# A change to a kernel

A Trainium2 kernel in Tile for eight cores. Each change is traced through the code before it is run; then its result is given, and at the end why.

## The inputs

From the reference program:

~~~python
D_MODEL = 1024
BATCH = 1
SEQ = 256
DEPTH = 1
D_RNN = 1024
RG_BLOCKS = 4
RG_BW = D_RNN // RG_BLOCKS
CONV_W = 4
RG_C = 8.0
N_HEADS = 16
N_KV = 4
HEAD_DIM = 64
HPG = N_HEADS // N_KV
CMP_LEN = 32
CMP_STRIDE = 16
CMP_HID = 256
SEL_LEN = 64
SEL_TOPN = 16
WINDOW = 512
Q_BLK = 64
D_FF = -(-8 * D_MODEL // (3 * 256)) * 256
EPS = 1e-6
FORCE_SCORE = 1e6
Q_W = N_HEADS * HEAD_DIM
KV_W = N_KV * HEAD_DIM
IN_SPLITS = (D_RNN, D_RNN, Q_W, KV_W, KV_W, KV_W, KV_W, KV_W, KV_W, 3 * N_HEADS, 2 * D_MODEL)
D_IN = sum(IN_SPLITS)
kernel_name = "hawk_nsa_parallel_gated_hybrid"
_drawn_inputs = setup_float32
def setup_float32(seed: int = 0) -> dict:
    key = jax.random.key(0)
    ks = jax.random.split(key, 32)
    f32 = jnp.float32
    L = DEPTH
    def nrm(k, shape, fan_in):
        return jax.random.normal(k, shape, f32) * (fan_in ** -0.5)
    a0 = jax.random.uniform(ks[8], (L, D_RNN), f32, 0.9, 0.999)
    return {
        "x": jax.random.normal(ks[0], (BATCH, SEQ, D_MODEL), f32),
        "norm1": 1.0 + 0.02 * jax.random.normal(ks[1], (L, D_MODEL), f32),
        "w_in": nrm(ks[2], (L, D_MODEL, D_IN), D_MODEL),
        "conv_w": nrm(ks[3], (L, CONV_W, D_RNN), CONV_W),
        "conv_b": 0.01 * jax.random.normal(ks[4], (L, D_RNN), f32),
        "rg_wa": nrm(ks[5], (L, RG_BLOCKS, RG_BW, RG_BW), RG_BW),
        "rg_ba": 0.01 * jax.random.normal(ks[6], (L, D_RNN), f32),
        "rg_wi": nrm(ks[7], (L, RG_BLOCKS, RG_BW, RG_BW), RG_BW),
        "rg_bi": 0.01 * jax.random.normal(ks[9], (L, D_RNN), f32),
        "rg_lambda": jnp.log(a0) - jnp.log1p(-a0),
        "q_norm": 1.0 + 0.02 * jax.random.normal(ks[10], (L, HEAD_DIM), f32),
        "k_norm": 1.0 + 0.02 * jax.random.normal(ks[11], (L, 3, HEAD_DIM), f32),
        "cmp_pos_k": 0.02 * jax.random.normal(ks[12], (L, CMP_LEN, HEAD_DIM), f32),
        "cmp_pos_v": 0.02 * jax.random.normal(ks[13], (L, CMP_LEN, HEAD_DIM), f32),
        "cmp_k_w1": nrm(ks[14], (L, CMP_LEN * HEAD_DIM, CMP_HID), CMP_LEN * HEAD_DIM),
        "cmp_k_w2": nrm(ks[15], (L, CMP_HID, HEAD_DIM), CMP_HID),
        "cmp_v_w1": nrm(ks[16], (L, CMP_LEN * HEAD_DIM, CMP_HID), CMP_LEN * HEAD_DIM),
        "cmp_v_w2": nrm(ks[17], (L, CMP_HID, HEAD_DIM), CMP_HID),
        "w_rg_out": nrm(ks[18], (L, D_RNN, D_MODEL), D_RNN),
        "w_nsa_out": nrm(ks[19], (L, Q_W, D_MODEL), Q_W),
        "w_o": nrm(ks[20], (L, D_MODEL, D_MODEL), D_MODEL),
        "norm2": 1.0 + 0.02 * jax.random.normal(ks[21], (L, D_MODEL), f32),
        "w_gate": nrm(ks[22], (L, D_MODEL, D_FF), D_MODEL),
        "w_up": nrm(ks[23], (L, D_MODEL, D_FF), D_MODEL),
        "w_down": nrm(ks[24], (L, D_FF, D_MODEL), D_FF),
    }
def setup_float32(seed=0):
    import zlib
    import numpy as np
    out = dict(_drawn_inputs(seed))
    spreads = {}
    factors = {'norm1': 6.776,
     'conv_b': 7.174,
     'rg_ba': 38.505,
     'rg_bi': 34.521,
     'q_norm': 8.0,
     'k_norm': 8.0,
     'cmp_pos_k': 41.208,
     'cmp_pos_v': 64.0,
     'norm2': 13.037}
    for name, (base, spread) in spreads.items():
        noise = np.random.default_rng([zlib.crc32(name.encode()), seed]).standard_normal(out[name].shape)
        drawn = base * np.exp(spread * noise) if base else spread * noise
        out[name] = __import__('jax').numpy.asarray(drawn.astype(out[name].dtype))
    for name, factor in factors.items():
        out[name] = (out[name] * factor).astype(out[name].dtype)
    return out
def setup_inputs():
    return {k: jnp.asarray(v).astype(jnp.bfloat16) for k, v in setup_float32(0).items()}
~~~

## The kernel

This version passes the check below. Parts that the changes do not touch are left out, as marked.

~~~python
import contextlib
import concourse.bass as bass
from concourse import mybir
from concourse.masks import make_identity
F32 = mybir.dt.float32
BF = mybir.dt.bfloat16
ALU = mybir.AluOpType
ACTF = mybir.ActivationFunctionType
AX = mybir.AxisListType
C8 = ("core_a", "core_b", "hbm")
C4 = ("core_a", "core_b")
GROUPS = [list(range(8))]
# ... lines 13 to 27 left out
def kernel(tc, ins, outs):
    nc = tc.nc
    V, S, G, T, SP = nc.vector, nc.scalar, nc.gpsimd, nc.tensor, nc.sync
    x, w_in, out = ins["x"], ins["w_in"][0], outs[0]
    with (
        tc.sbuf_pool(name="cst", bufs=1) as cst,
# ... lines 34 to 41 left out
    ):
# ... lines 43 to 48 left out
        prow1 = cst.tile([8, 128], BF, name="prow1")
        prowA = cst.tile([12, 128], BF, name="prowA")
        prowB = cst.tile([36, 128], BF, name="prowB")
        prow2 = cst.tile([8, 128], BF, name="prow2")
        lamc = cst.tile([128, 1], BF, name="lamc")
        SP.dma_start(out=xin[:, 0], in_=x[0, 0:128])
        S.dma_start(out=xin[:, 1], in_=x[0, 128:256])
        S.dma_start(out=prow1[:], in_=ins["norm1"][0].rearrange("(k p) -> k p", p=128))
        S.dma_start(out=lamc[:], in_=ins["rg_lambda"][0].rearrange("(p o) -> p o", o=1))
        sp_pid = SP.snap(SP.partition_id())
        sp_grp = SP.snap(sp_pid // 2)
        ident = cst.tile([128, 128], BF, name="ident")
        make_identity(nc, ident[:])
        one1 = cst.tile([128, 2], F32, name="one1")
        V.memset(one1[:], 1.0)
        V.memset(prowB[:], 0.0)
        ones = cst.tile([128, 128], BF, name="ones")
        V.memset(ones[:], 1.0)
        wz = cst.tile([128, 512], BF, name="wz")
        V.memset(wz[:], 0.0)
        def preload(func, after, name):
            d = cst.tile([128, 1], F32, name=name)
            S.activation(out=d[:], in_=after, func=func, scale=0.0, bias=1.0)
# ... lines 72 to 75 left out
        preload(ACTF.Softplus, one1[:, 0:1], "dm0")
        for dst, src in ((prowA[0:8, :], ins["conv_w"][0].rearrange("w (h p) -> (w h) p", p=128)),
# ... lines 78 to 82 left out
            G.dma_start(out=dst, in_=src)
        wi = w_in.rearrange("(k p) n -> p k n", p=128)
        w_q = wts.tile([128, 8, 128], BF, name="w_q")
        w_nat = wts.tile([128, 8, 304], BF, name="w_nat")
        w_rx = wts.tile([128, 8, 256], BF, name="w_rx")
        w_ry = wts.tile([128, 8, 128], BF, name="w_ry")
        w_kv = wts.tile([128, 8, 3, 64], BF, name="w_kv")
        w_mg = wts.tile([128, 8, 2, 128], BF, name="w_mg")
        KV0 = 3072
        w_c1 = wts.tile([128, 2, 16, 256], BF, name="w_c1")
        w_c2 = wts.tile([128, 2, 2, 64], BF, name="w_c2")
        w_a = wts.tile([128, 2, 2, 128], BF, name="w_a")
        w_ro = wts.tile([128, 1024], BF, name="w_ro")
        w_no = wts.tile([128, 1024], BF, name="w_no")
        SP.dma_start(out=w_q[:], in_=wi[:, :, bass.ds(sp_pid * 128 + 2048, 128)])
        SP.dma_start(out=w_rx[:], in_=wi[:, :, bass.ds(sp_grp * 256, 256)])
        SP.dma_start(out=w_a[:, 0], in_=ins["rg_wa"][0, 0].rearrange("(k p) n -> p k n", p=128))
        SP.dma_start(out=w_a[:, 1], in_=ins["rg_wi"][0, 0].rearrange("(k p) n -> p k n", p=128))
        for dst, src in ((0, 2), (1, 4), (2, 3), (3, 5)):
            SP.dma_start(out=w_nat[:, :, dst * 64:(dst + 1) * 64],
                         in_=wi[:, :, bass.ds(sp_grp * 64 + (KV0 + src * 256), 64)])
        SP.dma_start(out=w_nat[:, :, 256:304], in_=wi[:, :, 4608:4656])
        for m in range(2):
            SP.dma_start(out=w_kv[:, :, m, :], in_=wi[:, :, bass.ds(sp_grp * 64 + (KV0 + m * 256), 64)])
        SP.dma_start(out=w_c1[:, 0], in_=ins["cmp_k_w1"][0].rearrange("(j p) h -> p j h", p=128))
        SP.dma_start(out=w_c2[:, 0], in_=ins["cmp_k_w2"][0].rearrange("(j p) h -> p j h", p=128))
# ... lines 109 to 118 stand in the diff
        w_o = wts.tile([128, 8, 1024], BF, name="w_o")
        SP.dma_start(out=w_o[:, 0:4], in_=ins["w_o"][0, 0:512].rearrange("(k p) n -> p k n", p=128))
        SP.dma_start(out=w_o[:, 4:8], in_=ins["w_o"][0, 512:1024].rearrange("(k p) n -> p k n", p=128))
        w_g = wts.tile([128, 8, 352], BF, name="w_g")
        SP.dma_start(out=w_g[:], in_=ins["w_gate"][0].rearrange("(k p) n -> p k n", p=128))
        w_u = wts.tile([128, 8, 352], BF, name="w_u")
        SP.dma_start(out=w_u[:], in_=ins["w_up"][0].rearrange("(k p) n -> p k n", p=128))
        w_d = wts.tile([128, 3, 1024], BF, name="w_d")
        SP.dma_start(out=w_d[:, 0:2, :], in_=ins["w_down"][0, 0:256].rearrange("(k p) n -> p k n", p=128))
        SP.dma_start(out=w_d[0:96, 2, :], in_=ins["w_down"][0, 256:352])
        mhalf = cst.tile([128, 8], F32, name="mhalf")
        V.memset(mhalf[:], -0.5)
        qz = act.tile([128, 4, 256], BF, name="qz")
        V.memset(qz[:], 0.0)
        perm = cst.tile([128, 128], BF, name="perm")
        V.tensor_copy(perm[:, 0:64], ident[:, 64:128])
        V.tensor_copy(perm[:, 64:128], ident[:, 0:64])
        bones = cst.tile([128, 2], BF, name="bones")
        V.memset(bones[:], 0.0)
        V.memset(bones[0:64, 0:1], 1.0)
        V.memset(bones[64:128, 1:2], 1.0)
        mask = cst.tile([128, 128], BF, name="mask")
# ... lines 141 to 145 left out
        cb = ps([128, 512], name="cb", tag="c")
        warm(4)
        par1 = cst.tile([128, 8], F32, name="par1")
        ssx = act.tile([128, 2], F32, name="ssx")
        sq = tmp.tile([128, 1024], BF, name="sq")
        S.activation(out=sq[:], in_=xin[:, 0, :], func=ACTF.Square, accum_out=ssx[:, 0:1])
        pTs = [ps([128, 2, 256], BF, name="pT", tag=t) for t in "sssr"]
        def x_trans(i):
            for k in range(8):
                T.transpose(pTs[k // 2][:, k % 2, i * 128:(i + 1) * 128], xin[:, i, k * 128:(k + 1) * 128], ident[:])
        def pT(k):
            return pTs[k // 2][:, k % 2, :]
        x_trans(0)
        pps1 = ps([128, 8], BF, name="pps1")
        T.transpose(pps1[:], prow1[:], ident[0:8, 0:8])
        x_trans(1)
        sq = tmp.tile([128, 1024], BF, name="sq")
        V.tensor_tensor_reduce(out=sq[:], in0=xin[:, 1, :], in1=xin[:, 1, :], scale=1.0, scalar=0.0,
                               op0=ALU.mult, op1=ALU.add, accum_out=ssx[:, 1:2])
        V.tensor_copy(par1[:], pps1[:])
        V.tensor_scalar(out=ssx[:], in0=ssx[:], scalar1=1.0 / 1024, scalar2=1e-6, op0=ALU.mult, op1=ALU.add)
        rsx = act.tile([128, 2], F32, name="rsx")
        G.tensor_tensor(out=rsx[:], in0=ssx[:], in1=mhalf[:, 0:2], op=ALU.pow)
# ... lines 169 to 182 stand in the diff
        pq = ps([128, 256], name="pq")
        for a in range(4):
# ... lines 185 to 196 stand in the diff
        parB = cst.tile([128, 36], F32, name="parB")
        gk = cst.tile([128, 2], F32, name="gk")
        hb = cst.tile([128, 2], F32, name="hb")
# ... lines 200 to 212 stand in the diff
        def params_a():
            T.matmul(pA, lhsT=prowA[:], rhs=ident[0:12, 0:12], start=True, stop=True)
            V.tensor_copy(parA[:], pA)
            V.tensor_scalar(out=sp4[:, 0:1], in0=sp[:], scalar1=4.0, scalar2=None, op0=ALU.mult)
            V.tensor_scalar(out=sp4[:, 1:2], in0=sp[:], scalar1=-4.0, scalar2=None, op0=ALU.mult)
            V.tensor_scalar(out=hb[:], in0=parA[:, 10:12], scalar1=0.5, scalar2=None, op0=ALU.mult)
# ... lines 219 to 233 stand in the diff
            S.copy(Rb[:], pR)
        qsq = act.tile([128, 256], BF, name="qsq")
        def q_ev():
            V.tensor_copy(qz[0:64, 0, :], pq[0:64, :])
            V.tensor_copy(qz[64:128, 3, :], pq[64:128, :])
        rq = act.tile([128, 2, 2], F32, name="rq")
        rq0 = act.tile([128, 4], F32, name="rq0")
        def q_swap():
            pqs = ps([128, 256], name="pqs")
            T.matmul(pqs[:], lhsT=perm[:], rhs=qz[:, 0, :], start=True, stop=False)
            T.matmul(pqs[:], lhsT=perm[:], rhs=qz[:, 3, :], start=False, stop=True)
            V.tensor_copy(qz[64:128, 1, :], pqs[64:128, :])
            S.copy(qz[0:64, 2, :], pqs[0:64, :])
        def q_rms():
            prq = ps([128, 4], name="prq")
            for i in range(2):
                T.matmul(prq[:, 2 * i:2 * i + 2], lhsT=qsq[:, i * 128:(i + 1) * 128], rhs=bones[:], start=True, stop=True)
            for i in range(2):
                V.tensor_scalar(out=rq0[:, 2 * i:2 * i + 2], in0=prq[:, 2 * i:2 * i + 2], scalar1=1.0 / 64,
                                scalar2=eqk[:, i:i + 1], op0=ALU.mult, op1=ALU.add)
        kT = act.tile([128, 256], BF, name="kT")
        vN = act.tile([128, 2, 128], BF, name="vN")
        gth = act.tile([128, 2, 48], F32, name="gth")
        ssk = act.tile([128, 4], F32, name="ssk")
        rk = act.tile([128, 4], F32, name="rk")
        gt = act.tile([128, 2, 3, 2], F32, name="gt")
        pns = []
# ... lines 261 to 269 stand in the diff
            kk = tmp.tile([128, 128], F32, name="kk")
            V.tensor_copy(kk[:], p[:, 0:128])
            for a in range(2):
                sk = tmp.tile([128, 64], BF, name="sk")
                V.tensor_tensor_reduce(out=sk[:], in0=kk[:, a * 64:(a + 1) * 64], in1=kk[:, a * 64:(a + 1) * 64], scale=1.0, scalar=0.0,
                                       op0=ALU.mult, op1=ALU.add, accum_out=ssk[:, 2 * i + a:2 * i + a + 1])
            kks.append(kk)
            V.tensor_scalar(out=ssk[:, 2 * i:2 * i + 2], in0=ssk[:, 2 * i:2 * i + 2], scalar1=1.0 / 64,
                            scalar2=eqk[:, i:i + 1], op0=ALU.mult, op1=ALU.add)
            V.tensor_scalar(out=vN[:, i, :], in0=p[:, 128:256], scalar1=rsx[:, i:i + 1], scalar2=None, op0=ALU.mult)
        def nat_g(i):
            S.activation(out=gth[:, i, :], in_=pns[i][:, 256:304], func=ACTF.Tanh, scale=hrs[:, i:i + 1])
        kks = []
        kns = []
        def k_norm(i):
            kn = tmp.tile([128, 128], BF, name="kn")
            for a in range(2):
                V.tensor_scalar(out=kn[:, a * 64:(a + 1) * 64], in0=kks[i][:, a * 64:(a + 1) * 64],
                                scalar1=rk[:, 2 * i + a:2 * i + a + 1], scalar2=None, op0=ALU.mult)
            kns.append(kn)
        def k_trans():
            pk = ps([128, 256], BF, name="pk", tag="s")
            for i in range(2):
                T.transpose(pk[:, i * 128:(i + 1) * 128], kns[i][:], ident[:])
            V.tensor_scalar(out=kT[:], in0=pk[:], scalar1=gk[:, 0:1], scalar2=None, op0=ALU.mult)
        def gates():
            for i in range(2):
                V.tensor_scalar(out=gt[:, i], in0=gth[:, i, :].rearrange("p (b h) -> p b h", b=3)[:, :, bass.ds(v_pid * 2, 2)],
                                scalar1=0.5, scalar2=0.5, op0=ALU.mult, op1=ALU.add)
# ... lines 299 to 307 left out
        def scores():
            s0 = ps([128, 4, 128], name="s0", tag="s")
            sps.append(s0)
            for c in range(4):
                T.matmul(s0[:, c, :], lhsT=qz[:, c, 0:128], rhs=kT[:, 0:128], start=True, stop=False)
                T.matmul(s0[:, c, :], lhsT=ident[:], rhs=mask[:], start=False, stop=True)
            for h in range(2):
                s = ps([128, 2, 256], name="s1", tag="s")
                sps.append(s)
                for a in range(2):
                    T.matmul(s[:, a, :], lhsT=qz[:, 2 * h + a, 128:256], rhs=kT[:], start=True, stop=False)
                    T.matmul(s[:, a, 128:256], lhsT=ident[:], rhs=mask[:], start=False, stop=True)
        def smax(i, h):
            V.reduce_max(out=mx[:, i, 2 * h:2 * h + (4 if i == 0 else 2)], in_=sps[i + h][:], axis=AX.X)
            for g in ((0, 1) if i == 0 else (h,)):
                V.tensor_scalar(out=nb[:, i, 2 * g:2 * g + 2], in0=mx[:, i, 2 * g:2 * g + 2], scalar1=rq[:, i, g:g + 1],
                                scalar2=-1.0, op0=ALU.mult, op1=ALU.mult)
        def sexp(i, h):
            for a in range(2):
# ... lines 327 to 329 left out
                S.activation(out=dst, in_=src, func=ACTF.Exp, scale=rq[:, i, h:h + 1], bias=nb[:, i, c:c + 1],
                             accum_out=sums[:, i, c:c + 1])
        def pscale(i, h):
# ... lines 333 to 335 left out
            V.tensor_tensor(out=rs[:, i, c0:c1].rearrange("p (h a) -> p h a", a=2), in0=rs[:, i, c0:c1].rearrange("p (h a) -> p h a", a=2),
                            in1=gt[:, i, 1:3, hs_[0]:hs_[-1] + 1].rearrange("p a h -> p h a"), op=ALU.mult)
# ... lines 338 to 340 left out
        def ptrans(i, h):
            if i == 0:
                pt0 = ps([128, 4, 128], BF, name="pt0", tag="s")
                for c in range(4):
                    T.transpose(pt0[:, c, :], P0[:, c, :], ident[:])
                V.tensor_copy(PT0[:], pt0[:])
            else:
                pt1 = ps([128, 2, 2, 128], BF, name="pt1", tag="s")
                for a in range(2):
                    for b in range(2):
                        T.transpose(pt1[:, a, b, :], P1[:, 2 * h + a, b * 128:(b + 1) * 128], ident[:])
# ... lines 352 to 364 left out
        def rg_x(hf):
            p = projT(lambda k: w_rx[:, k, hf * 128:(hf + 1) * 128], "prx", tag="ar"[hf])
            rxs.append(p)
        def rg_zx(hf):
            p = rxs[hf]
            V.tensor_tensor(out=zx[:, hf, 3:259], in0=p[:], in1=Rb[:], op=ALU.mult)
        def rg_conv(hf):
            pc = ps([128, 256], name="pc", tag="ra"[hf])
            for j in range(4):
                T.matmul(pc[:], lhsT=cdiag[:, 2 * j + hf, :], rhs=zx[:, hf, j:j + 256], start=(j == 0), stop=(j == 3))
            V.tensor_scalar(out=xr[:, hf, :], in0=pc[:], scalar1=parA[:, 8 + hf:9 + hf], scalar2=None, op0=ALU.add)
        def rg_gate(m):
# ... lines 377 to 379 left out
            S.activation(out=thg[:, m, :], in_=p[:], func=ACTF.Tanh, scale=0.5, bias=hb[:, m:m + 1])
        def rg_a1():
            S.activation(out=av[:], in_=thg[:, 0, :], func=ACTF.Exp, scale=sp4[:, 1:2], bias=sp4[:, 1:2])
            S.activation(out=tl[:], in_=thg[:, 0, :], func=ACTF.Tanh, scale=sp4[:, 0:1], bias=sp4[:, 0:1])
        def rg_a2():
            V.tensor_tensor(out=a2[:], in0=av[:], in1=av[:], op=ALU.mult)
        def rg_a3():
            V.scalar_tensor_tensor(out=m2[:], in0=a2[:], scalar=1.0, in1=tl[:], op0=ALU.add, op1=ALU.mult)
        def rg_ui():
            V.scalar_tensor_tensor(out=u[:], in0=thg[:, 1, :], scalar=1.0,
                                   in1=xr[:, bass.ds(v_half, 1), :].rearrange("p o t -> p (o t)"), op0=ALU.add, op1=ALU.mult)
        def rg_sqrt():
            S.activation(out=m2[:], in_=m2[:], func=ACTF.Sqrt)
            preload(ACTF.Exp, m2[:, 1:2], "dm2")
        def rg_scan():
            V.memset(m2[:, 0:1], 1.0)
            V.tensor_tensor(out=u[:], in0=u[:], in1=m2[:], op=ALU.mult)
            V.tensor_tensor_scan(out=hs[:], data0=av[:], data1=u[:], initial=0.0, op0=ALU.mult, op1=ALU.add)
        SQC = 0.044715 ** 0.5
        GC = 0.7978845608028654
        def rg_y():
            p = projT(lambda k: w_ry[:, k, :], "pry", tag="r")
            V.tensor_tensor(out=zy[:], in0=p[:], in1=Rb[:], op=ALU.mult)
            S.activation(out=y2[:], in_=zy[:], func=ACTF.Square, scale=SQC)
            V.scalar_tensor_tensor(out=y2[:], in0=y2[:], scalar=1.0, in1=zy[:], op0=ALU.add, op1=ALU.mult)
        def rg_y2():
            S.activation(out=y2[:], in_=y2[:], func=ACTF.Tanh, scale=GC)
            V.scalar_tensor_tensor(out=zy[:], in0=y2[:], scalar=1.0, in1=zy[:], op0=ALU.add, op1=ALU.mult)
        def rg_u():
            V.scalar_tensor_tensor(out=ua[:], in0=zy[:], scalar=0.25, in1=hs[:], op0=ALU.mult, op1=ALU.mult)
        def out_proj(w, act_in, dst, tags):
            for n2 in range(4):
                p = ps([128, 2, 256], name="po", tag=tags[n2])
                for n in range(2):
                    T.matmul(p[:, n, :], lhsT=w[:, (2 * n2 + n) * 128:(2 * n2 + n + 1) * 128], rhs=act_in, start=True, stop=True)
                if n2 % 2 == 0:
                    V.tensor_copy(dst[:, 2 * n2:2 * n2 + 2, :], p[:])
                else:
                    S.copy(dst[:, 2 * n2:2 * n2 + 2, :], p[:])
        ya = act.tile([128, 8, 256], BF, name="ya")
# ... lines 420 to 433 stand in the diff
        st4 = act.tile([128, 4], F32, name="st4")
        st5 = act.tile([128, 4], F32, name="st5")
        def strided(ap, hf):
            a0 = ap[:, hf:hf + 1]
            return bass.AP(a0.tensor, a0.offset, [list(a0.ap[0]), [2, 16], [16, 15]])
        cps = []
        def cmp_z(m):
            p = projT(lambda k: w_kv[:, k, m:m + 2].rearrange("p a b -> p (a b)"), "pkc")
            cps.append(p)
        def cmp_blk(m):
# ... lines 444 to 462 stand in the diff
        def cmp_w2(m):
            for c in range(2):
                T.matmul(pc2[0:15, m, :], lhsT=hidb[:, m, c, :], rhs=w_c2[:, m, c, :], start=(c == 0), stop=(c == 1))
# ... lines 466 to 497 stand in the diff
                T.matmul(pct[:, c, :], lhsT=pcn[:, c, :], rhs=ident[:], start=True, stop=True)
            V.tensor_copy(pcT[0:16], pct[:])
        oT = act.tile([128, 256], BF, name="oT")
        ovs = []
        def pv_main():
            po = ps([128, 2, 128], name="pov")
            ovs.append(po)
            for h in range(2):
                r = slice(64 * h, 64 * h + 64)
                for a in range(2):
                    T.matmul(po[r, 0, :], lhsT=vN[:, 0, a * 64:(a + 1) * 64], rhs=PT0[:, 2 * h + a, :], start=(a == 0), stop=False)
                T.matmul(po[r, 0, :], lhsT=vc[:], rhs=pcT[:, h, :], start=False, stop=True)
                for a in range(2):
                    for b in range(2):
                        T.matmul(po[r, 1, :], lhsT=vN[:, b, a * 64:(a + 1) * 64], rhs=PT1[:, 2 * h + a, b, :],
                                 start=(a == 0 and b == 0), stop=False)
                T.matmul(po[r, 1, :], lhsT=vc[:], rhs=pcT[:, 2 + h, :], start=False, stop=True)
            V.tensor_copy(oT[:], po[:].rearrange("p a b -> p (a b)"))
        mgz = act.tile([128, 2, 256], F32, name="mgz")
        mgt = act.tile([128, 2, 256], BF, name="mgt")
        mg_r = act.tile([128, 8, 2, 32], BF, name="mg_r")
        def mg(m):
            p = projT(lambda k: w_mg[:, k, m, :], "pmg")
            V.tensor_tensor(out=mgz[:, m, :], in0=p[:], in1=Rb[:], op=ALU.mult)
            S.activation(out=mgt[:, m, :], in_=mgz[:, m, :], func=ACTF.Tanh, scale=0.5)
        h2r = act.tile([128, 8, 8, 32], BF, name="h2r")
        Rn = act.tile([128, 8, 32], F32, name="Rn")
        x1c = act.tile([128, 8, 32], BF, name="x1c")
        yd_r = [act.tile([128, 8, 128], BF, name=f"yd_r{i}") for i in range(2)]
        fr = [act.tile([128, 8, 128], BF, name=f"fr{i}") for i in range(2)]
        dsts = [ya_r, mg_r, yb_r, h2r, Rn, x1c, *yd_r, *fr]
        cc = stack.enter_context(tc.collective(replica_groups=GROUPS, shared_outs=[d[:] for d in dsts], sems=len(dsts)))
        def xchg(dst, src, **pat):
# ... lines 531 to 617 stand in the diff
        rg_u()
        pscale(0, 0)
        ptrans(0, 0)
        pscale(1, 0)
# ... lines 622 to 640 stand in the diff
        order.enter_context(tc.manual_schedule(engines={mybir.EngineType.PE}))
        def sum8(src, tag):
            p = ps([128, 256], name="psum8", tag=tag)
# ... lines 644 to 650 stand in the diff
        p = sum8(ya_r, "a")
        V.scalar_tensor_tensor(out=t1[:], in0=mg_r[:, :, 0, :], scalar=1.0, in1=p[:].rearrange("p (a b) -> p a b", a=8),
                               op0=ALU.add, op1=ALU.mult)
        px1 = ps([128, 8, 32], name="px1", tag="s")
        warm(5)
        p = sum8(yb_r, "a")
        V.scalar_tensor_tensor(out=t2[:], in0=mg_r[:, :, 1, :], scalar=1.0, in1=p[:].rearrange("p (a b) -> p a b", a=8),
                               op0=ALU.add, op1=ALU.mult)
        V.tensor_tensor(out=tT[:], in0=t1[:], in1=t2[:], op=ALU.add)
        warm(3)
        for n in range(8):
            T.matmul(px1[:, n, :], lhsT=xown[:, n * 128:(n + 1) * 128], rhs=ident2[:], start=True, stop=False)
            for k in range(8):
                T.matmul(px1[:, n, :], lhsT=w_o[:, k, n * 128:(n + 1) * 128], rhs=tT[:, k, :], start=False, stop=(k == 7))
        warm(4)
        h2 = act.tile([128, 8, 32], BF, name="h2")
        V.tensor_tensor(out=h2[:], in0=px1[:], in1=g2h[:].unsqueeze(2).to_broadcast([128, 8, 32]), op=ALU.mult)
        xchg(h2r, h2[:], repeat="R p k t -> S p k R t")
        x1q = act.tile([128, 8, 32], BF, name="x1q")
        S.activation(out=x1q[:], in_=px1[:], func=ACTF.Square, scale=0.5)
# ... lines 671 to 675 left out
        V.tensor_scalar(out=r2[:, 0, :], in0=pn2[:], scalar1=1.0 / 1024, scalar2=1e-6, op0=ALU.mult, op1=ALU.add)
        S.activation(out=r2[:, 0, :], in_=r2[:, 0, :], func=ACTF.Sqrt)
        preload(ACTF.Silu, r2[:, 0, 0:1], "dm4")
        V.reciprocal(r2[:, 1, :], r2[:, 0, :])
        xchg(Rn, r2[:, 1, :], repeat="R p t -> S p R t")
        x1b = act.tile([128, 8, 32], BF, name="x1b")
        V.tensor_scalar(out=x1b[:], in0=px1[:], scalar1=0.5, scalar2=None, op0=ALU.mult)
        xchg(x1c, x1b[:], rearrange="R p S t -> S p R t")
        ff = act.tile([128, 3, 256], BF, name="ff")
        Rf = Rn[:].rearrange("p a b -> p (a b)")
        for f in range(3):
# ... lines 687 to 696 left out
            S.activation(out=sg[0:m, :], in_=sg[0:m, :], func=ACTF.Silu)
# ... lines 698 to 701 left out
        pdn = [[ps([128, 512], name="pdn", tag=t) for t in tt] for tt in ("ss", "sc")]
# ... lines 703 to 709 left out
        for i in range(2):
# ... lines 711 to 713 left out
            S.copy(yd[i][:, 512:1024], pdn[i][1][:])
            xchg(yd_r[i], yd[i][:].rearrange("p (s c) -> p s c", s=8), rearrange="R p S c -> S p R c")
        warm(3)
        for i in range(2):
            pf = ps([128, 128], name="pf", tag="a")
            T.matmul(pf[:], lhsT=x1c[:].rearrange("p a b -> p (a b)")[:, i * 128:(i + 1) * 128], rhs=ident[:],
                     start=True, stop=False)
            for r in range(8):
                T.matmul(pf[:], lhsT=ident[:], rhs=yd_r[i][:, r, :], start=False, stop=(r == 7))
            V.tensor_copy(fo[i][:], pf[:])
            xchg(fr[i], fo[i][:], repeat="R p c -> S p R c")
            (SP if i == 0 else S).dma_start(out=out[0, i * 128:(i + 1) * 128, :], in_=fr[i][:].rearrange("p a b -> p (a b)"))
        order.close()
~~~

## The check

Each version is built for the chip and then run in the instruction-level simulator with its race detector on. The run must end, and the outputs must be finite and agree with the reference within bounds. A version can fail by a data race, a semaphore race, a deadlock, NaN or inf, wrong values, a read of memory that it has not written, or a refusal by the build. The simulator fills memory that was never written with NaN and refuses most reads of bytes that still belong to an earlier tile. Tile gives a tile its slot at its first write; tiles of one tag take their slots in the order in which the code first writes them, while other ready work may be reordered; a deadlock over slots is found when the kernel is built.

## Change 1, to the kernel above

~~~diff
--- before.py
+++ after.py
@@ -109,10 +109,10 @@
         SP.dma_start(out=w_ry[:], in_=wi[:, :, bass.ds(sp_pid * 128 + 1024, 128)])
         SP.dma_start(out=w_c1[:, 1], in_=ins["cmp_v_w1"][0].rearrange("(j p) h -> p j h", p=128))
         SP.dma_start(out=w_c2[:, 1], in_=ins["cmp_v_w2"][0].rearrange("(j p) h -> p j h", p=128))
+        SP.dma_start(out=w_mg[:, :, 0, :], in_=wi[:, :, bass.ds(sp_pid * 128 + 4656, 128)])
         SP.dma_start(out=w_ro[:], in_=ins["w_rg_out"][0])
+        SP.dma_start(out=w_mg[:, :, 1, :], in_=wi[:, :, bass.ds(sp_pid * 128 + 5680, 128)])
         SP.dma_start(out=w_no[:], in_=ins["w_nsa_out"][0])
-        for m in range(2):
-            SP.dma_start(out=w_mg[:, :, m, :], in_=wi[:, :, bass.ds(sp_pid * 128 + (4656 + 1024 * m), 128)])
         xown = act.tile([128, 1024], BF, name="xown")
         V.memset(xown[:], 0.0)
         SP.dma_start(out=xown[0:32, :], in_=x[0, bass.ds(sp_pid * 32, 32), :])
@@ -169,14 +169,10 @@
         eqk = act.tile([128, 2], F32, name="eqk")
         V.tensor_scalar(out=eqk[:], in0=ssx[:], scalar1=1e-6, scalar2=None, op0=ALU.mult)
         hT = act.tile([128, 8, 256], BF, name="hT")
-        hL = act.tile([128, 8, 256], BF, name="hL")
-        def projT(w, name, lo=False, tag="a"):
+        def projT(w, name, tag="a"):
             p = ps([128, 256], name=name, tag=tag)
             for k in range(8):
-                T.matmul(p[:], lhsT=w(k), rhs=hT[:, k, :], start=(k == 0), stop=(k == 7 and not lo))
-            if lo:
-                for k in range(8):
-                    T.matmul(p[:], lhsT=w(k), rhs=hL[:, k, :], start=False, stop=(k == 7))
+                T.matmul(p[:], lhsT=w(k), rhs=hT[:, k, :], start=(k == 0), stop=(k == 7))
             return p
         sp = cst.tile([128, 1], F32, name="sp")
         S.activation(out=sp[:], in_=lamc[:], func=ACTF.Softplus, scale=-1.0)
@@ -185,12 +181,9 @@
             S.activation(out=hT[:, a, :], in_=pT(a), func=ACTF.Copy, scale=par1[:, a:a + 1])
             V.tensor_scalar(out=hT[:, a + 4, :], in0=pT(a + 4), scalar1=par1[:, a + 4:a + 5], scalar2=None, op0=ALU.mult)
             for k in (a, a + 4):
-                T.matmul(pq[:], lhsT=w_q[:, k, :], rhs=hT[:, k, :], start=(k == 0), stop=False)
-        preload(ACTF.Exp, sp[:], "dm1")
+                T.matmul(pq[:], lhsT=w_q[:, k, :], rhs=hT[:, k, :], start=(k == 0), stop=(k == 7))
         sp4 = cst.tile([128, 2], F32, name="sp4")
         hrs = act.tile([128, 2], F32, name="hrs")
-        rsh = act.tile([128, 2], BF, name="rsh")
-        rsl = act.tile([128, 2], F32, name="rsl")
         dg = act.tile([128, 2, 2, 128], BF, name="dg")
         Rb = act.tile([128, 256], F32, name="Rb")
         parA = cst.tile([128, 12], F32, name="parA")
@@ -200,13 +193,15 @@
         cdiag = cst.tile([128, 8, 128], BF, name="cdiag")
         ident2 = cst.tile([128, 32], BF, name="ident2")
         g2h = cst.tile([128, 8], F32, name="g2h")
-        cm01 = cst.tile([128, 2, 2, 15], F32, name="cm01")
-        cmb = cst.tile([128, 2, 2, 15], F32, name="cmb")
+        cmask = cst.tile([128, 2, 15], BF, name="cmask")
+        cval = cst.tile([128, 2], F32, name="cval")
+        gtv = act.tile([128, 2, 2], F32, name="gtv")
+        posb = cst.tile([128, 32], BF, name="posb")
         kcT = act.tile([128, 15], BF, name="kcT")
         vc = act.tile([128, 64], BF, name="vc")
         pcT = act.tile([128, 4, 128], BF, name="pcT")
         pcn = act.tile([128, 4, 16], BF, name="pcn")
-        blk = act.tile([128, 2, 16, 16], BF, name="blk")
+        blk = act.tile([128, 2, 16, 15], BF, name="blk")
         G.affine_select(out=mask[:], in_=mask[:], compare_op=ALU.is_ge, fill=-1e30, base=0,
                         pattern=[[-1, 128]], channel_multiplier=1)
         pA, pB, pR = cb[:, 208:220], cb[:, 220:256], cb[:, 256:512]
@@ -219,15 +214,15 @@
         def params_b():
             T.matmul(pB, lhsT=prowB[:], rhs=ident[0:36, 0:36], start=True, stop=True)
             V.tensor_copy(parB[:], pB)
+            G.tensor_copy(posb[:], parB[:, 4:36])
             V.tensor_scalar(out=gk[:, 0:1], in0=parB[:, 0:1], scalar1=parB[:, 1:2], scalar2=0.125, op0=ALU.mult, op1=ALU.mult)
             V.tensor_scalar(out=gk[:, 1:2], in0=parB[:, 0:1], scalar1=parB[:, 2:3], scalar2=0.125, op0=ALU.mult, op1=ALU.mult)
         def diag_r():
             for i in range(2):
-                G.tensor_scalar(out=dg[:, 0, i, :], in0=ident[:], scalar1=rsx[:, i:i + 1], scalar2=None, op0=ALU.mult)
-            G.tensor_copy(rsh[:], rsx[:])
-            G.tensor_tensor(out=rsl[:], in0=rsx[:], in1=rsh[:], op=ALU.subtract)
+                V.tensor_scalar(out=dg[:, 0, i, :], in0=ident[:], scalar1=rsx[:, i:i + 1], scalar2=None, op0=ALU.mult)
             for i in range(2):
-                G.tensor_scalar(out=dg[:, 1, i, :], in0=ident[:], scalar1=rsl[:, i:i + 1], scalar2=None, op0=ALU.mult)
+                V.scalar_tensor_tensor(out=dg[:, 1, i, :], in0=ident[:], scalar=rsx[:, i:i + 1], in1=dg[:, 0, i, :],
+                                       op0=ALU.mult, op1=ALU.subtract)
         def bcast_r():
             for l in range(2):
                 T.matmul(pR, lhsT=ones[:], rhs=dg[:, l].rearrange("p a b -> p (a b)"), start=(l == 0), stop=(l == 1))
@@ -261,9 +256,7 @@
         def nat(i):
             p = ps([128, 304], name="pnat", tag="s")
             for k in range(8):
-                T.matmul(p[:], lhsT=hT[:, k, i * 128:(i + 1) * 128], rhs=w_nat[:, k, :], start=(k == 0), stop=False)
-            for k in range(8):
-                T.matmul(p[:, 0:128], lhsT=hL[:, k, i * 128:(i + 1) * 128], rhs=w_nat[:, k, 0:128], start=False, stop=(k == 7))
+                T.matmul(p[:], lhsT=hT[:, k, i * 128:(i + 1) * 128], rhs=w_nat[:, k, :], start=(k == 0), stop=(k == 7))
             pns.append(p)
         def nat_ev(i):
             p = pns[i]
@@ -420,14 +413,14 @@
         ya_r = act.tile([128, 8, 8, 32], BF, name="ya_r")
         yb = act.tile([128, 8, 256], BF, name="yb")
         yb_r = act.tile([128, 8, 8, 32], BF, name="yb_r")
-        hidps = cb[:, 0:64].rearrange("p (m c n) -> p m c n", m=2, c=2)
+        hidps = cb[:, 0:60].rearrange("p (m c n) -> p m c n", m=2, c=2)
         pc2 = cb[:, 64:192].rearrange("p (m d) -> p m d", m=2)
         pkt = cb[0:64, 192:207]
         sc = cb[:, 256:316].rearrange("p (a b c) -> p a b c", a=2, b=2)
-        hidx = act.tile([128, 2, 2, 15], F32, name="hidx")
         hid2 = act.tile([128, 2, 2, 15], F32, name="hid2")
         hidb = act.tile([128, 2, 2, 15], BF, name="hidb")
         kcs = act.tile([128, 64], BF, name="kcs")
+        kch = act.tile([128, 64], F32, name="kch")
         kcn = act.tile([128, 64], BF, name="kcn")
         ssc = act.tile([128, 2], F32, name="ssc")
         e4 = act.tile([128, 4, 15], F32, name="e4")
@@ -444,19 +437,18 @@
             for hf in range(2):
                 p = cps[(m + hf) % 2]
                 r = slice(64 * hf, 64 * hf + 64)
-                V.tensor_tensor(out=blk[r, m, :, 0:15], in0=strided(p[r, :], hf), in1=strided(Rb[r, :], hf), op=ALU.mult)
+                V.tensor_tensor(out=blk[r, m], in0=strided(p[r, :], hf), in1=strided(Rb[r, :], hf), op=ALU.mult)
         def cmp_hid(m):
             for c in range(2):
                 for j in range(16):
+                    T.matmul(hidps[:, m, c, :], lhsT=w_c1[:, m, j, c * 128:(c + 1) * 128],
+                             rhs=posb[:, 16 * m + j:16 * m + j + 1].to_broadcast([128, 15]), start=(j == 0), stop=False)
+                for j in range(16):
                     T.matmul(hidps[:, m, c, :], lhsT=w_c1[:, m, j, c * 128:(c + 1) * 128], rhs=blk[:, m, j, :],
-                             start=(j == 0), stop=(j == 15))
+                             start=False, stop=(j == 15))
         def cmp_gelu(m):
-            hx, h2_ = hidx[:, m], hid2[:, m]
-            V.tensor_copy(hx, hidps[:, m, :, 15:16].to_broadcast([128, 2, 15]))
-            V.tensor_tensor(out=hx, in0=hidps[:, m, :, 0:15], in1=hx, op=ALU.add)
+            hx, h2_ = hidps[:, m], hid2[:, m]
             S.activation(out=h2_, in_=hx, func=ACTF.Square, scale=SQC)
-        def cmp_gelu2(m):
-            hx, h2_ = hidx[:, m], hid2[:, m]
             V.scalar_tensor_tensor(out=h2_, in0=h2_, scalar=1.0, in1=hx, op0=ALU.add, op1=ALU.mult)
             S.activation(out=h2_, in_=h2_, func=ACTF.Tanh, scale=GC)
             V.scalar_tensor_tensor(out=hidb[:, m], in0=h2_, scalar=1.0, in1=hx, op0=ALU.add, op1=ALU.mult)
@@ -466,32 +458,32 @@
             if m == 1:
                 V.tensor_scalar(out=vc[0:15, :], in0=pc2[0:15, 1, :], scalar1=0.5, scalar2=None, op0=ALU.mult)
         def cmp_kn():
-            S.activation(out=kcs[0:15, :], in_=pc2[0:15, 0, :], func=ACTF.Square, scale=0.5, accum_out=ssc[0:15, 0:1])
+            V.tensor_scalar(out=kch[0:15, :], in0=pc2[0:15, 0, :], scalar1=0.5, scalar2=None, op0=ALU.mult)
+            V.tensor_tensor_reduce(out=kcs[0:15, :], in0=kch[0:15, :], in1=kch[0:15, :], scale=1.0, scalar=0.0,
+                                   op0=ALU.mult, op1=ALU.add, accum_out=ssc[0:15, 0:1])
             V.tensor_scalar(out=ssc[0:15, 0:1], in0=ssc[0:15, 0:1], scalar1=1.0 / 64, scalar2=1e-6, op0=ALU.mult, op1=ALU.add)
             G.tensor_tensor(out=ssc[0:15, 1:2], in0=ssc[0:15, 0:1], in1=mhalf[0:15, 0:1], op=ALU.pow)
-            V.tensor_scalar(out=kcn[0:15, :], in0=pc2[0:15, 0, :], scalar1=ssc[0:15, 1:2], scalar2=0.5, op0=ALU.mult, op1=ALU.mult)
+            V.tensor_scalar(out=kcn[0:15, :], in0=kch[0:15, :], scalar1=ssc[0:15, 1:2], scalar2=None, op0=ALU.mult)
         def cmp_s():
             T.matmul(pkt, lhsT=kcn[0:15, :], rhs=ident[0:15, 0:15], start=True, stop=True)
             V.tensor_scalar(out=kcT[0:64, :], in0=pkt, scalar1=gk[0:64, 1:2], scalar2=None, op0=ALU.mult)
             for i in range(2):
                 for h in range(2):
-                    T.matmul(sc[:, i, h, :], lhsT=qz[:, 2 * h, i * 128:(i + 1) * 128], rhs=kcT[:], start=True, stop=True)
-        def b15(ap):
-            return ap.unsqueeze(2).to_broadcast([128, 4, 15])
+                    T.matmul(sc[:, i, h, :], lhsT=qz[:, 2 * h, i * 128:(i + 1) * 128], rhs=kcT[:], start=True, stop=False)
+                    T.matmul(sc[:, i, h, :], lhsT=ident[:], rhs=cmask[:, i, :], start=False, stop=True)
         def cmp_sm():
-            V.tensor_tensor(out=e4[:], in0=sc.rearrange("p a b c -> p (a b) c"), in1=b15(rq[:].rearrange("p a b -> p (a b)")), op=ALU.mult)
-            V.tensor_tensor(out=e4[:], in0=e4[:], in1=cmb[:].rearrange("p a b c -> p (a b) c"), op=ALU.add)
-            V.reduce_max(out=st4[:], in_=e4[:], axis=AX.X)
-            V.tensor_tensor(out=e4[:], in0=e4[:], in1=b15(st4[:]), op=ALU.subtract)
-            S.activation(out=e4[:], in_=e4[:], func=ACTF.Exp)
+            V.reduce_max(out=st4[:], in_=sc.rearrange("p a b c -> p (a b) c"), axis=AX.X)
+            V.scalar_tensor_tensor(out=st4[:], in0=st4[:], scalar=-1.0, in1=rq[:].rearrange("p a b -> p (a b)"),
+                                   op0=ALU.mult, op1=ALU.mult)
+            for i in range(2):
+                for h in range(2):
+                    S.activation(out=e4[:, 2 * i + h, :], in_=sc[:, i, h, :], func=ACTF.Exp, scale=rq[:, i, h:h + 1],
+                                 bias=st4[:, 2 * i + h:2 * i + h + 1], accum_out=st5[:, 2 * i + h:2 * i + h + 1])
         def cmp_sm2():
-            V.tensor_tensor(out=e4[:], in0=e4[:], in1=cm01[:].rearrange("p a b c -> p (a b) c"), op=ALU.mult)
-            V.reduce_sum(out=st5[:], in_=e4[:], axis=AX.X)
-            V.tensor_scalar(out=st5[:], in0=st5[:], scalar1=1e-30, scalar2=None, op0=ALU.max)
+            V.tensor_tensor(out=gtv[:], in0=gt[:, :, 0, :], in1=cval[:].unsqueeze(2).to_broadcast([128, 2, 2]), op=ALU.mult)
             V.reciprocal(st5[:], st5[:])
-            V.tensor_tensor(out=st5[:].rearrange("p (i h) -> p i h", i=2), in0=st5[:].rearrange("p (i h) -> p i h", i=2),
-                            in1=gt[:, :, 0, :], op=ALU.mult)
-            V.tensor_tensor(out=pcn[:, :, 0:15], in0=e4[:], in1=b15(st5[:]), op=ALU.mult)
+            V.tensor_tensor(out=st5[:], in0=st5[:], in1=gtv[:].rearrange("p i h -> p (i h)"), op=ALU.mult)
+            V.tensor_tensor(out=pcn[:, :, 0:15], in0=e4[:], in1=st5[:].unsqueeze(2).to_broadcast([128, 4, 15]), op=ALU.mult)
         def cmp_pt():
             pct = ps([16, 4, 128], name="pct")
             for c in range(4):
@@ -531,87 +523,86 @@
             sem = cc.sems[[d is dst for d in dsts].index(True)]
             inc = cc.remote_dma_broadcast_einops(dst[:], src, remote_sem=sem, **pat)
             cc.wait_inc(sem, inc, acquire=[dst[:]])
+        S.activation(out=qsq[:], in_=pq[:], func=ACTF.Square)
+        diag_r()
+        params_a()
+        bcast_r()
         rg_x(0)
-        params_a()
+        q_ev()
+        for r in (0, 2, 4, 6):
+            S.activation(out=cdiag[:, r, :], in_=ident[:], func=ACTF.Copy, scale=parA[:, r:r + 1])
         rg_x(1)
-        diag_r()
-        bcast_r()
-        for r in (0, 2, 4, 6, 1, 3, 5, 7):
-            S.activation(out=cdiag[:, r, :], in_=ident[:], func=ACTF.Copy, scale=parA[:, r:r + 1])
+        rg_zx(0)
+        for r in (1, 3, 5, 7):
+            V.tensor_scalar(out=cdiag[:, r, :], in0=ident[:], scalar1=parA[:, r:r + 1], scalar2=None, op0=ALU.mult)
+        rg_zx(1)
         for dst, src in ((prowB[4:20, :], ins["cmp_pos_k"][0].rearrange("(j l) d -> j (l d)", l=2)),
                          (prowB[20:36, :], ins["cmp_pos_v"][0].rearrange("(j l) d -> j (l d)", l=2)),
                          (prow2[:], ins["norm2"][0].rearrange("(k p) -> k p", p=128))):
             G.dma_start(out=dst, in_=src)
-        for k in range(8):
-            if k == 7:
-                rg_zx(0)
-                rg_zx(1)
-                rg_conv(0)
-                rg_conv(1)
-            V.scalar_tensor_tensor(out=hL[:, k, :], in0=pT(k), scalar=par1[:, k:k + 1], in1=hT[:, k, :],
-                                   op0=ALU.mult, op1=ALU.subtract)
-            T.matmul(pq[:], lhsT=w_q[:, k, :], rhs=hL[:, k, :], start=False, stop=(k == 7))
-        S.activation(out=qsq[:], in_=pq[:], func=ACTF.Square)
+        G.memset(kcT[:], 0.0)
+        G.memset(vc[:], 0.0)
+        G.memset(pcT[:], 0.0)
+        G.memset(pcn[:], 0.0)
+        G.memset(cmask[:], 0.0)
+        G.memset(cval[:], 1.0)
+        for i in range(2):
+            G.affine_select(out=cmask[:, i, :], in_=cmask[:, i, :], compare_op=ALU.is_ge, fill=-1e30,
+                            base=128 * i - 31, pattern=[[-16, 15]], channel_multiplier=1)
+            G.affine_select(out=cval[:, i:i + 1], in_=cval[:, i:i + 1], compare_op=ALU.is_ge, fill=0.0,
+                            base=128 * i - 31, pattern=[[0, 1]], channel_multiplier=1)
+        G.tensor_scalar(out=ident2[:], in0=ident[:, 0:32], scalar1=2.0, scalar2=None, op0=ALU.mult)
+        preload(ACTF.Exp, sp[:], "dm1")
+        q_swap()
+        q_rms()
+        rg_conv(0)
+        rg_conv(1)
         rg_gate(0)
         rg_gate(1)
         rg_a1()
-        q_ev()
-        nat(0)
         V.tensor_scalar(out=hrs[:], in0=rsx[:], scalar1=0.5, scalar2=None, op0=ALU.mult)
         rg_ui()
-        q_swap()
-        q_rms()
         rg_a2()
+        nat(0)
+        nat(1)
         nat_ev(0)
         rg_a3()
-        nat(1)
         G.tensor_copy(w_kv[:, :, 2, :], w_kv[:, :, 0, :])
         G.tensor_tensor(out=rk[:, 0:2], in0=ssk[:, 0:2], in1=mhalf[:, 0:2], op=ALU.pow)
         rg_sqrt()
         nat_ev(1)
         G.tensor_tensor(out=rk[:, 2:4], in0=ssk[:, 2:4], in1=mhalf[:, 0:2], op=ALU.pow)
         G.tensor_tensor(out=rq[:].rearrange("p a b -> p (a b)"), in0=rq0[:], in1=mhalf[:, 0:4], op=ALU.pow)
+        params_b()
         nat_g(0)
         nat_g(1)
-        params_b()
         cmp_z(0)
         k_norm(0)
+        cmp_z(1)
         k_norm(1)
-        cmp_z(1)
-        for m in range(2):
-            G.tensor_copy(blk[:, m, :, 15], parB[:, 4 + 16 * m:20 + 16 * m])
         k_trans()
         cmp_blk(0)
         scores()
-        G.memset(kcT[:], 0.0)
-        G.memset(vc[:], 0.0)
-        G.memset(pcT[:], 0.0)
-        G.memset(pcn[:], 0.0)
-        G.memset(cm01[:], 1.0)
-        for i in range(2):
-            for h in range(2):
-                G.affine_select(out=cm01[:, i, h, :], in_=cm01[:, i, h, :], compare_op=ALU.is_ge, fill=0.0,
-                                base=128 * i - 31, pattern=[[-16, 15]], channel_multiplier=1)
-        G.tensor_scalar(out=cmb[:], in0=cm01[:], scalar1=-1.0, scalar2=1e30, op0=ALU.add, op1=ALU.mult)
-        G.tensor_scalar(out=ident2[:], in0=ident[:, 0:32], scalar1=2.0, scalar2=None, op0=ALU.mult)
         smax(0, 0)
         order.close()
+        cmp_hid(0)
+        cmp_gelu(0)
+        cmp_w2(0)
+        cmp_kn()
+        cmp_s()
         sexp(0, 0)
-        cmp_hid(0)
         smax(1, 0)
         sexp(0, 1)
-        cmp_gelu(0)
-        cmp_gelu2(0)
         smax(1, 1)
         rg_scan()
+        gates()
         sexp(1, 0)
-        cmp_w2(0)
-        cmp_kn()
+        cmp_sm()
         cmp_blk(1)
         sexp(1, 1)
-        gates()
-        cmp_s()
-        cmp_sm()
+        cmp_hid(1)
+        cmp_gelu(1)
+        cmp_w2(1)
         cmp_sm2()
         rg_y()
         rg_y2()
@@ -622,19 +613,15 @@
         ptrans(1, 0)
         pscale(1, 1)
         ptrans(1, 1)
-        cmp_hid(1)
-        cmp_gelu(1)
-        cmp_gelu2(1)
-        cmp_w2(1)
         cmp_pt()
+        pv_main()
         out_proj(w_ro, ua[:], ya, "rara")
         xchg(ya_r, ya[:].rearrange("p n (s t) -> p n s t", s=8), rearrange="R p n S t -> S p R n t")
-        pv_main()
         out_proj(w_no, oT[:], yb, "rsrs")
         mg(0)
         mg(1)
+        xchg(yb_r, yb[:].rearrange("p n (s t) -> p n s t", s=8), rearrange="R p n S t -> S p R n t")
         xchg(mg_r, mgt[:].rearrange("p m (s t) -> p m s t", s=8), rearrange="R p m S t -> S p R m t")
-        xchg(yb_r, yb[:].rearrange("p n (s t) -> p n s t", s=8), rearrange="R p n S t -> S p R n t")
         ppg = ps([128, 8], BF, name="ppg")
         T.transpose(ppg[:], prow2[:], ident[0:8, 0:8])
         V.tensor_scalar(out=g2h[:], in0=ppg[:], scalar1=0.5, scalar2=None, op0=ALU.mult)
@@ -644,7 +631,7 @@
             for r in range(8):
                 T.matmul(p[:], lhsT=ident[:], rhs=src[:, r].rearrange("p a b -> p (a b)"), start=(r == 0), stop=(r == 7))
             return p
-        preload(ACTF.Sqrt, yb[:, 7, 255:256], "dm3")
+        preload(ACTF.Sqrt, mgt[:, 1, 255:256], "dm3")
         t1 = act.tile([128, 8, 32], F32, name="t1")
         t2 = act.tile([128, 8, 32], F32, name="t2")
         tT = act.tile([128, 8, 32], BF, name="tT")
~~~

### Trace

**Step 1. Hunks in order.**
1. The two `w_mg` loads become straight lines, at columns 4656 and 5680, issued around `w_ro`.
2. `hL` and the `lo` branch of `projT` go.
3. The `pq` group closes at k == 7. `rsh` and `rsl` go, and the dm1 preload moves later.
4. `cm01` and `cmb` become `cmask`, `cval`, `gtv`; `posb` is new; `blk` shrinks to 15 columns.
5. `posb` is written in `params_b`, and `diag_r` moves from G to V.
6. `nat` loses its low part.
7. `hidps` becomes `cb[:, 0:60]`; `hidx` goes and `kch` comes.
8. `cmp_hid` adds position matmuls; `cmp_gelu` reads PSUM directly.
9. `cmp_kn` is rewritten around `kch`; `cmp_s`, `cmp_sm`, `cmp_sm2` are rewritten around `cmask` and `cval`.
10. The main sequence is reordered (PSUM tags a, r, s and bank cb).
11. `yb_r` is exchanged before `mg_r`; dm3 hangs on `mgt`.

**Step 2. Loads and pq.** 4656 + 1024 = 5680, so both halves of `w_mg` are filled. The pq loop runs k = 0,4,1,5,2,6,3,7: start falls on the first matmul and `stop=(k == 7)` on the last. Both readers, `qsq` and `q_ev`, follow.

**Step 3. diag_r.** Is the low part still right? `dg[:, 0]` is bf16(ident·rsx). The second operation computes ident·rsx − `dg[:, 0]` and rounds it to bf16, which is the old `rsl` diagonal. All operands are in SBUF, with an fp32 [128,1] scalar. `bcast_r` follows `diag_r`, and both `rg_zx` calls follow `bcast_r`, so `Rb` exists when read.

**Step 4. New names.** `posb` is written from `parB[:, 4:36]` right after the `parB` copy, and `params_b` precedes `cmp_hid(0)`. The prowB DMA is traced before `params_b`. Column 16m+j matches rows 4+16m+j of `prowB`, as the old `blk[..., 15]` did. `kch` is written before both its reads. `gtv` needs `gt`; `gates()` precedes `cmp_sm2`. `cmask` and `cval` are filled by G before `cmp_s`. The removed `hL`, `hidx`, `cm01`, `cmb` and `b15` have no printed user left.

**Step 5. Shapes.** `strided` yields [64, 16, 15], and `blk[r, m]` is [64, 16, 15]. `hidps` holds 2·2·15 = 60 columns, ending before `pc2` at 64. The GELU `scalar_tensor_tensor` has one PSUM input, `hx`, beside `h2_` in SBUF; the Trainium skill's PSUM page allows VectorE one. G touches only SBUF in every added line.

**Step 6. Bank cb.** Can a start clear an open group's bits? For m=0, c=0 the group is 16 position matmuls (start at j=0) and then 16 block matmuls (stop at j=15); c=1 starts only afterwards. The `sc` groups now take two matmuls, opened and closed consecutively in the code: (0,0), (0,1), (1,0), (1,1). `cmp_hid(1)` is traced later and starts in the same bank. All are slices of one tile `cb`, and same-bank TensorE pairs keep queue order, so that start stays outside the open `sc` group. ScalarE and VectorE reads of this bank are serialized against TensorE writes within the tensor. No collision follows.

**Step 7. Slots.** The `ps` definition is left out, so its default tag and counts are not visible. The old code kept `pTs[3]` live while `rg_x(1)` took another r slot; that overlap remains, but `pTs` now frees earlier. If the default tag is a, pq and prx0 are live; pq is released by `q_ev`, prx0 by `rg_zx(0)`, both traced before `q_swap` and `q_rms` allocate. `rg_conv(1)` follows the reads of pqs and prq. The two `pkc` tiles live until `cmp_blk(1)`; between them and it, the printed requests are pk and the score tiles, all tag s, plus uses of cb. `pct` and `pov` come after `cmp_blk(1)`. For s: nat(0), nat(1), released by `nat_g`; then pk, released by `kT`; then s0, s1, s1, read by `sexp` before any `ptrans`. No cycle appears.

**Step 8. Masked rows of the compressed scores.** Column n of row p in half i stays if p + 128i − 31 − 16n ≥ 0. Row 0: all 15 masked. Row 31: column 0 survives. Row 127 of half 1: 224 − 16n is 0 at n=14, so all survive. In partly masked rows exp gives 0 for masked columns and the sum is at least about 1.

For rows 0–30 every `sc` is −1e30 as rounded to bf16, since finite scores vanish beside it. `st4` = round(1e30·rq), and the activation forms rq·(−1e30) + st4. With a product rounded first, the sum is 0, exp is 1, st5 is 15, and `cval` = 0 makes the row of `pcn` zero. With a single rounding, which the Trainium skill's ScalarE page states for the chip, the residue is the product's rounding error, near 1e22: exp becomes 0 or inf. Then reciprocal(0)·0 or inf·0 is NaN. Does the simulator round once? No printed line says, so this remains a possible fault, not a proven one.

**Step 9. Precision.** Without `hL`, q and k carry bf16 rounding of `hT`, about 0.001 relative rms. Gains of 8·8·0.125 make score spread near 64. `qz`, `kn` and `kT` were already rounded to bf16, so score noise near 0.11 grows to about 0.14. With 256 tokens there are four selection blocks and 16 picks, so no selection can flip. A modest growth, with the bound unseen.

**Step 10. Exchange.** Each `xchg` takes its own `sems` entry by destination, so swapping `yb_r` and `mg_r` leaves waits and increments paired. `mgt` is fully written by `mg(1)` before dm3 reads it.

**Step 11. Weighing.** Ordering, slots, banks and definitions close on the printed lines. The riskiest new access is the `Exp` over fully masked `sc` rows. It is closed by `cval` in `gtv` only if product and bias cancel exactly; NaN is the main alternative, followed by wrong values from the lost low parts. The forecast is a pass with moderate confidence.

Verdict before the run: it passes the check (chance of passing: 66 in 100).

### Result

The version produced NaN or inf.

~~~text
concourse.bass_interp.WorkerFailure: Worker process crashed during simulation: 1 (exit code 1), 2 (exit code 1), 3 (exit code 1), 4 (exit code 1), 5 (exit code 1), 6 (exit code 1), 7 (exit code 1), 8 (exit code 1)
Worker 1 raised bass_rust.NonfiniteError: dt.float32@cb_215_set+256:[[512, 128], [1, 15]]_acted has 270 nonfinite elements, 14.0625%
(The other workers' errors are in this exception's `raised`, and on stderr.)
~~~

## Trying a fix

Step 8 found this fault. cb at +256 is sc[:, 0, 0, :], 128·15 = 1920 inputs to the `Exp`; 270 nonfinite are 18 whole rows of its 31 fully masked ones. A smaller `cmask` fill bounds the residue, and `cval` still zeroes those rows.

~~~diff
--- before.py
+++ after.py
@@ -548,5 +548,5 @@
         G.memset(cval[:], 1.0)
         for i in range(2):
-            G.affine_select(out=cmask[:, i, :], in_=cmask[:, i, :], compare_op=ALU.is_ge, fill=-1e30,
+            G.affine_select(out=cmask[:, i, :], in_=cmask[:, i, :], compare_op=ALU.is_ge, fill=-1e6,
                             base=128 * i - 31, pattern=[[-16, 15]], channel_multiplier=1)
             G.affine_select(out=cval[:, i:i + 1], in_=cval[:, i:i + 1], compare_op=ALU.is_ge, fill=0.0,
~~~

With rq near 0.15 the masked product is about -1.5e5, whose fp32 rounding error is below 0.01, so exp stays near 1 at the maximum and `cval` zeroes the row. Normalised scores are bounded near 512, so masked columns of partly masked rows still give exp 0. No count or space changes. What remains is a later fault not yet reached, or wrong values from the removed low parts. Chance of passing: 82 in 100.

The patched version passed the check.

The 270 nonfinite elements are results of the `Exp`, not inputs to it: the masked `sc` values were finite. The pass confirms that bounding the fill ends these nonfinite results, and that the values agree with the smaller fill; the patched version was not run on a chip. It cures the fault: the residue becomes small against `Exp`. No overlap and no part of the change is given up. `mask` keeps its -1e30 fill and needs no mending, since its diagonal leaves every row an unmasked column.

## Why change 1 failed

The rule is the single rounding of `fma(x, scale, bias)`, which the Trainium skill's page "ScalarE: Activation LUTs" gives as measured on trn2. A bias stored as a rounded product does not cancel the unrounded one, so the residue grows with the fill.

The first kernel subtracted a stored fp32 maximum from stored fp32 values, exactly 0 in such rows, and had `cm01` and a 1e-30 floor.

On a chip the run would be harmed too, though it was not run there: with the measured single rounding the residue is the same, and inf in `e4` times a zero `st5` gives NaN in `pcn`.

The trace in hindsight. Step 8 reached the failing arithmetic and then let it go: "Does the simulator round once? No printed line says, so this remains a possible fault, not a proven one." The step had itself cited the page's single rounding. On that rule a rounded product cancels the unrounded one in all 31 rows only by chance, so the fault was near certain. Both operations and their shared `rq` were printed.

Step 8 also saw that `cval` cannot turn inf or a zero sum into zero. Step 11 nevertheless forecast a pass, although it named exact cancellation as the condition that closes the case.

Step 9's noise figures, 0.11 and 0.14, rest on no printed measurement. The patched version also runs without `hL` and passes the check, so that second worry was no fault there. Step 7's "that overlap remains" is false, though harmless: with `hL` gone the last printed reads of `pTs[3]` are the `hT` copies of the `pq` loop, traced before `rg_x(1)`.

To carry over. When a change replaces a stored subtraction of the row maximum by an activation's scale and bias, compute the residue for fully masked rows with the fused single rounding, and check whether a zero factor applied afterwards meets inf or a zero sum.
